# A change to a kernel

A Trainium2 kernel in raw Bass. Each change is traced through the code before it is run; then its result is given, and at the end why.

## The inputs

From the reference program:

~~~python
D_MODEL = 2048
BATCH = 1
SEQ = 256
DEPTH = 2
HEAD_DIM = 128
N_HEADS = D_MODEL // HEAD_DIM
BLOCK = 128
GRID_W = 64
ROW_WIN = 8
COL_WIN = 16
A_HEADS = N_HEADS // 2
B_HEADS = N_HEADS // 2
DIFF_QK_DIM = HEAD_DIM // 2
LAMBDA_INIT = 0.2
C_HEADS = N_HEADS // 2
C_PATTERNS = ((128, 1), (512, 4), (2048, 16))
C_GROUPS = len(C_PATTERNS)
D_HEADS = N_HEADS // 2
D_KV_HEADS = D_HEADS // 4
D_HALF_WINDOW = 128
ROPE_THETA = 500000.0
ROPE_FRACTION = 4
RMS_EPS = 1e-6
NEG_INF = -1e30
EVEN_IN_WIDTHS = (
    A_HEADS * HEAD_DIM, A_HEADS * HEAD_DIM, A_HEADS * HEAD_DIM, A_HEADS * HEAD_DIM,
    B_HEADS * 2 * DIFF_QK_DIM, B_HEADS * 2 * DIFF_QK_DIM, B_HEADS * HEAD_DIM, B_HEADS * HEAD_DIM,
)
EVEN_OUT = A_HEADS * HEAD_DIM + B_HEADS * HEAD_DIM
ODD_OUT = C_HEADS * HEAD_DIM + D_HEADS * HEAD_DIM
kernel_name = "hybrid_natten_diff_dilated_swa_encoder"
_drawn_inputs = setup_inputs
def setup_inputs(seed: int = 0) -> dict:
    key = jax.random.key(seed)
    ks = jax.random.split(key, 16)
    d = D_MODEL
    def nrm(k, shape, scale):
        return jax.random.normal(k, shape, jnp.float32) * scale
    even_in = sum(EVEN_IN_WIDTHS)
    odd_in = sum(ODD_IN_WIDTHS)
    return {
        "x": nrm(ks[0], (BATCH, SEQ, D_MODEL), 1.0),
        "l0_pre_g": 1.0 + nrm(ks[1], (d,), 0.05),
        "l0_w_in": nrm(ks[2], (d, even_in), d ** -0.5),
        "l0_rpb": nrm(ks[3], (A_HEADS, 2 * ROW_WIN - 1, 2 * COL_WIN - 1), 0.5),
        "l0_lam_q1": nrm(ks[4], (DIFF_QK_DIM,), 0.1),
        "l0_lam_k1": nrm(ks[5], (DIFF_QK_DIM,), 0.1),
        "l0_lam_q2": nrm(ks[6], (DIFF_QK_DIM,), 0.1),
        "l0_lam_k2": nrm(ks[7], (DIFF_QK_DIM,), 0.1),
        "l0_subln_g": 1.0 + nrm(ks[8], (HEAD_DIM,), 0.05),
        "l0_w_out": nrm(ks[9], (EVEN_OUT, d), EVEN_OUT ** -0.5),
        "l0_post_g": 1.0 + nrm(ks[10], (d,), 0.05),
        "l1_pre_g": 1.0 + nrm(ks[11], (d,), 0.05),
        "l1_w_in": nrm(ks[12], (d, odd_in), d ** -0.5),
        "l1_sink": nrm(ks[13], (D_HEADS,), 1.0),
        "l1_w_out": nrm(ks[14], (ODD_OUT, d), ODD_OUT ** -0.5),
        "l1_post_g": 1.0 + nrm(ks[15], (d,), 0.05),
    }
def setup_inputs(seed=0):
    import zlib
    import numpy as np
    out = dict(_drawn_inputs(seed))
    spreads = {}
    factors = {'l1_sink': 8.0}
    for name, (base, spread) in spreads.items():
        noise = np.random.default_rng([zlib.crc32(name.encode()), seed]).standard_normal(out[name].shape)
        drawn = base * np.exp(spread * noise) if base else spread * noise
        out[name] = jnp.asarray(drawn.astype(out[name].dtype))
    for name, factor in factors.items():
        out[name] = (out[name] * factor).astype(out[name].dtype)
    return out
~~~

## The kernel

This version passes the check below. Parts that the changes do not touch are left out, as marked.

~~~python
from contextlib import ExitStack
import math
import numpy as np
import concourse.bass as bass
from concourse import mybir
ALU = mybir.AluOpType
ACT = mybir.ActivationFunctionType
AX_X = mybir.AxisListType.X
F32 = mybir.dt.float32
F32R = mybir.dt.float32r
P = 128
SEQ = 256
D_MODEL = 2048
NT = SEQ // P
KT = D_MODEL // P
NB = 512
CK = 4
CHUNKS = KT // CK
HEAD = 128
UH = NB // HEAD
BODY = 3 * CHUNKS
RAW = 4
SPLIT = 3
NEG = -1.0e30
EPS = 1e-6
OUT_BLOCKS = D_MODEL // NB
GRID_W = 64
ROWS = SEQ // GRID_W
RPB_R, RPB_C = 15, 31
SCALE = HEAD ** -0.5
SCALE_B = (HEAD // 2) ** -0.5
LAMBDA_INIT = 0.2
BODIES = (5, 8)
LAYER_CHUNKS = [n * BODY + CHUNKS + OUT_BLOCKS * CHUNKS for n in BODIES]
CHUNK0 = (0, LAYER_CHUNKS[0])
ALL_CHUNKS = sum(LAYER_CHUNKS)
OUT_ORDER = ([(0, c) for c in range(3)] + [(1, c) for c in range(3)] + [(0, 3), (1, 3)]
             + [(2, c) for c in range(4)] + [(3, c) for c in range(4)])
OUT_SET = (1, 2, 0, 1)
GATE_SLOTS = (0, 1, 2, 4)
TURN_SLOTS = (1, 2, 3, 5)
OUT_SLOTS = tuple(CHUNKS + OUT_ORDER.index((n, 3)) + 1 for n in range(OUT_BLOCKS))
PROJ0 = (0, 3 * BODIES[0] + 1)
CONST_COLS = {}
_at = 0
for _name, _n in (("ident", P), ("mask_a", SEQ), ("mask_w", NT * SEQ), ("mask_g1", P), ("mask_g2", P),
                  ("mask_d", NT * SEQ), ("cos0", 256), ("sin0", 256), ("cos1", 256), ("sin1", 256)):
    CONST_COLS[_name] = (_at, _n)
    _at += _n
CONST_N = _at
class Unit:
    def __init__(self, kind, layer, body, index, step=0, mask=None):
        self.kind, self.layer, self.mask = kind, layer, mask
        self.step = step
        self.body = body + step
        self.index = index + step
        self.heads = 8 if kind == "D" else UH
    def head(self, j):
        return 4 * self.index + j
    def plain(self, j):
        return self.head(j) - (2 * UH if self.layer else 0)
    def diff(self, j):
        return self.head(j) - 2 * UH
    def at(self, j):
        return 5 + 2 * j if self.kind == "D" else 6 + 4 * j
    def stages(self, h, *offsets):
        return [j for j in range(self.heads) if h - self.at(j) in offsets]
ATTENTION = [
    ("A", 0, 1, 0, 2, None), ("B", 0, 3, 2, 2, None),
    ("W", 1, 1, 4, 2, "mask_w"), ("G", 1, 3, 6, 2, "mask_g1"), ("G", 1, 5, 8, 2, "mask_g2"),
    ("D", 1, 7, 10, 1, "mask_d"),
]
def build(nc, weights, x_nat, x_perm, consts, pre_g, post_g, rpb, lam, subln, sink, out):
    with ExitStack() as ctx:
        def sb(name, shape, dt=F32):
            return ctx.enter_context(nc.sbuf_tensor(name, shape, dt))
        def sem(name):
            return ctx.enter_context(nc.semaphore(name))
        raw = sb("raw", [P, RAW, CK * NB])
        w_hi = sb("w_hi", [P, SPLIT, CK * NB], F32R)
        w_lo = sb("w_lo", [P, SPLIT, CK * NB], F32R)
        act_hi = sb("act_hi", [P, KT, SEQ], F32R)
        act_lo = sb("act_lo", [P, KT, SEQ], F32R)
        unit = sb("unit", [P, 3, NT, NB])
        mix = sb("mix", [P, NT, D_MODEL])
        resid = sb("resid", [P, NT, D_MODEL])
        qT = sb("qT", [P, UH * SEQ])
        kT = sb("kT", [P, UH * SEQ])
        scores = sb("scores", [P, 2, NT * SEQ])
        probs = sb("probs", [P, 2, NT * SEQ])
        pT = sb("pT", [P, 2 * SEQ])
# ... lines 92 to 135 left out
        acc = [[ctx.enter_context(nc.psum_tensor(f"acc{s}_{t}", [P, NB], F32)) for t in range(NT)]
               for s in range(3)]
        bank = [ctx.enter_context(nc.psum_tensor(f"bank_{n}", [P, NB], F32)) for n in ("x", "y")]
        X, Y = bank
        names = ("consts_in x_in bias_in vecs_in resid_in postg_in out_sent "
                 "hi_ready lo_ready chunk_used proj_ready roped rope_a "
                 "turn_full turn_hi turn_taken qk_full qk_ready "
                 "s_full masked maxed negm_ready probs_ready sink_ready "
                 "map0_full map1_full map0_max map1_max map0_neg map1_neg map0_exp map1_exp b_inv b_w b_scaled "
                 "pt_full pt_ready o_full o_squared o_taken unit_done "
                 "m_new m_diff m_exp m_wsum m_rsum m_old m_scaled "
                 "pre_sq pre_sum pre_var pre_std pre_rdy lam_p lam_s lam_e lam_rdy bias_rdy negsink_rdy "
                 "y_sq y_scaled y_part y_sum y_var y_std y_rdy x_new "
                 "rs_v rs_s rs_rdy tanh_done gate_u gate_done").split()
        S = {n: sem(n) for n in names}
        landed = [sem(f"landed{i}") for i in range(RAW)]
        def const(name):
            a, n = CONST_COLS[name]
            return cst[:, a:a + n]
        ident = const("ident")
        def loops(eng, layer):
            yield None, 0, 0
            for kind, lay, body, index, count, mask in ATTENTION:
                if lay != layer:
                    continue
                if count == 1:
                    yield Unit(kind, lay, body, index, 0, mask), body, 0
                else:
                    with eng.Fori(0, count) as i:
                        yield Unit(kind, lay, body, index, i, mask), body, i
        block = ctx.enter_context(nc.Block())
        @block.sync
        def _(sp):
            for g in range(RAW):
                sp.dma_start(raw[:, g, :], weights[g]).then_inc(landed[g], 16)
            with sp.Fori(1, ALL_CHUNKS // RAW) as n:
                src = [sp.snap(n * RAW + r) for r in range(RAW)]
                free = [sp.snap(n * RAW + r - RAW + 1) for r in range(RAW)]
                for r in range(RAW):
                    sp.wait_ge(S["lo_ready"], free[r])
                    sp.dma_start(raw[:, r, :], weights[bass.ds(src[r], 1)].rearrange("a p n -> p (a n)")).then_inc(
                        landed[r], 16)
            for n in range(OUT_BLOCKS):
                cols = slice(n * NB, (n + 1) * NB)
                sp.wait_ge(S["x_new"], NT * (OUT_BLOCKS + n + 1))
                sp.dma_start(out[:, cols].rearrange("(t p) n -> p t n", p=P), resid[:, :, cols]).then_inc(S["out_sent"], 16)
            sp.wait_ge(S["out_sent"], 16 * OUT_BLOCKS)
        @block.gpsimd
        def _(pool):
            for t in range(NT):
                pool.dma_start(resid[:, t, :], x_nat[t * P:(t + 1) * P, :]).then_inc(S["x_in"], 16)
            pool.dma_start(cst[:, :], consts).then_inc(S["consts_in"], 16)
            pool.dma_start(preg[:, :, :], pre_g).then_inc(S["vecs_in"], 16)
            pool.dma_start(lamv[:, :, :].rearrange("p a b -> p (a b)"), lam.partition_broadcast(P)).then_inc(S["vecs_in"], 16)
            for t in range(NT):
                pool.dma_start(subg[:, t, :], subln.partition_broadcast(P)).then_inc(S["vecs_in"], 16)
            pool.dma_start(sinkb[:, :], sink.partition_broadcast(P)).then_inc(S["vecs_in"], 16)
            for t in range(NT):
                for half in range(2):
                    r = 2 * t + half
                    for h in range(8):
                        src = bass.AP(rpb.tensor, h * RPB_R * RPB_C + (7 - r) * RPB_C + 15 - (GRID_W - 1),
                                      [[1, GRID_W], [RPB_C, ROWS], [1, GRID_W]])
                        at = (h * NT + t) * SEQ
                        pool.dma_start(bias_in[half * 64:half * 64 + 64, at:at + SEQ].rearrange(
                            "p (j k) -> p j k", j=ROWS), src).then_inc(S["bias_in"], 16)
            pool.dma_start(postg[:, :], post_g[0].partition_broadcast(P)).then_inc(S["postg_in"], 16)
            def rotate(u, k, blk, cols, group):
                width = group // 4
                n_groups = NT * cols // group
                if cols == NB:
                    v = unit[:, blk, :, :].rearrange("p t (g c) -> p (t g) c", c=group)
                    view = lambda a: a.rearrange("p (g c) -> p g c", c=width)
                else:
                    v = unit[:, blk, :, 0:cols].rearrange("p t (g c) -> p t g c", c=group)
                    view = lambda a: a.rearrange("p (t g c) -> p t g c", t=NT, c=width)
                n = n_groups * width
                cos, sin = const(f"cos{u.layer}"), const(f"sin{u.layer}")
                if cols != NB:
                    sl = lambda a: a.rearrange("p (t g c) -> p t g c", t=NT, c=width)[:, :, 0:cols // group, :]
                    cos, sin = sl(cos), sl(sin)
                else:
                    cos, sin = view(cos), view(sin)
                rc, rs = view(rope_c[:, 0:n]), view(rope_s[:, 0:n])
                h = width // 2
                idx = (slice(None),) * (2 if cols == NB else 3)
                first, second, whole = idx + (slice(0, h),), idx + (slice(h, width),), idx + (slice(0, width),)
                count = 2 * (u.index - 2) + k
                pool.tensor_tensor(rc, v[whole], cos, ALU.mult).then_inc(S["rope_a"], 1)
                pool.tensor_tensor(rs[first], v[second], sin[first], ALU.mult).then_inc(S["rope_a"], 1)
                pool.tensor_tensor(rs[second], v[first], sin[second], ALU.mult).then_inc(S["rope_a"], 1)
                pool.wait_ge(S["rope_a"], 3 * count + 3)
                pool.tensor_tensor(v[whole], rc, rs, ALU.add).then_inc(S["roped"], 1)
            pool.wait_ge(S["consts_in"], 16)
            for layer in range(2):
                for u, _, _ in loops(pool, layer):
                    if u is None or u.kind == "A":
                        continue
                    turns = ((0, NB), (1, NB), (2, 2 * HEAD)) if u.kind == "D" else ((0, NB), (1, NB))
                    for k, (blk, cols) in enumerate(turns):
                        pool.wait_ge(S["proj_ready"], PROJ0[layer] + 3 * u.body - 2 + k)
                        pool.wait_ge(S["roped"], 2 * (u.index - 2) + k)
                        rotate(u, k, blk, cols, HEAD // 2 if layer == 0 else HEAD)
                if layer == 0:
                    pool.wait_ge(S["masked"], 2 * UH)
                    for t in range(NT):
                        pool.dma_start(resid[:, t, :], x_perm[t * P:(t + 1) * P, :]).then_inc(S["resid_in"], 16)
                    pool.wait_ge(S["y_scaled"], OUT_BLOCKS)
                    pool.dma_start(postg[:, :], post_g[1].partition_broadcast(P)).then_inc(S["postg_in"], 16)
        @block.tensor
        def _(pe):
            def half_chunk(g, buf, half, tiles, first):
                if half == 0:
                    pe.wait_ge(S["lo_ready"], g + 1)
                for kk in (2 * half, 2 * half + 1):
                    kt = first + kk
                    for t in range(NT):
                        sl = slice(t * P, (t + 1) * P)
                        cols = slice(kk * NB, (kk + 1) * NB)
                        for n, (a, w) in enumerate(((act_hi, w_hi), (act_hi, w_lo), (act_lo, w_hi))):
                            m = nc.tensor.matmul(tiles[t][:, :], a[:, kt, sl], w[:, buf, cols],
                                                 start=(kt == 0 and n == 0), stop=(kt == KT - 1 and n == 2))
                if half == 1:
                    m.then_inc(S["chunk_used"], 1)
            def turn(f, srcs):
                if f >= 2:
                    pe.wait_ge(S["turn_taken"], f - 1)
                for n, src in enumerate(srcs):
                    m = nc.tensor.transpose(bank[f % 2][:, n * P:(n + 1) * P], src, ident)
                m.then_inc(S["turn_full"], 1)
            def turn_x(layer, k):
                if layer == 1:
                    if k % 2 == 0:
                        pe.wait_ge(S["x_new"], 2 * (k // 2 + 1))
                turn(16 * layer + k, [resid[:, t, kt * P:(kt + 1) * P] for kt in (2 * k, 2 * k + 1) for t in range(NT)])
            def turn_mix(layer, c, f):
                if f == 0:
                    pe.wait_ge(S["gate_done"], 4 * layer + c + 1)
                k = 2 * c + f
                turn(16 * layer + 8 + k,
                     [mix[:, t, kt * P:(kt + 1) * P] for kt in (2 * k, 2 * k + 1) for t in range(NT)])
            def qk_fills(u, fills):
                for f in fills:
                    if u.kind == "D":
                        blk, h0 = ((0, 0), (0, 2), (1, 0), (1, 2), (2, 0))[f]
                        need = (1, 1, 2, 2, 3)[f]
                    else:
                        blk, h0 = ((0, 0), (0, 2), (1, 0), (1, 2))[f]
                        need = (1, 1, 2, 2)[f]
                    if f == 0:
                        pe.wait_ge(S["turn_taken"], 16 * u.layer + 8)
                        pe.wait_ge(S["o_taken"], u.head(0))
                    if f >= 2:
                        pe.wait_ge(S["qk_ready"], 4 * u.index + f - 1)
                    if u.kind == "A":
                        pe.wait_ge(S["proj_ready"], PROJ0[0] + 3 * (u.body - 1) + need)
                    else:
                        pe.wait_ge(S["roped"], 2 * (u.index - 2) + need)
                    for n, (h, t) in enumerate(((h0, 0), (h0, 1), (h0 + 1, 0), (h0 + 1, 1))):
                        m = nc.tensor.transpose(bank[f % 2][:, n * P:(n + 1) * P],
                                                unit[:, blk, t, h * HEAD:(h + 1) * HEAD], ident)
                    m.then_inc(S["qk_full"], 1)
            def score(u, j):
                q = qT[:, :] if j < UH else unit_out_flat
                jq, jk = j % UH, (j // UH if u.kind == "D" else j)
                pe.wait_ge(S["qk_ready"], 4 * u.index + (5 if u.kind == "D" else 4))
                if j > 0:
                    pe.wait_ge(S["masked"], u.plain(j))
                for t in range(NT):
                    lhs = q[:, jq * SEQ + t * P:jq * SEQ + (t + 1) * P]
# ... lines 306 to 312 left out
            def score_map(u, j, c):
                if c == 0:
                    pe.wait_ge(S["qk_ready"], 4 * u.index + 4)
                    if j > 0:
                        pe.wait_ge(S["map0_exp"], u.diff(j))
                else:
                    if j > 0:
                        pe.wait_ge(S["o_taken"], u.head(j))
                rows = slice(64 * c, 64 * c + 64)
                for t in range(NT):
# ... lines 323 to 326 left out
            def turn_probs(u, j):
                p = probs[:, j % 2, :]
                pe.wait_ge(S["probs_ready"], u.head(j) + 1)
                if j > 0:
                    pe.wait_ge(S["o_taken"], u.head(j))
                for t in range(NT):
                    for k in range(1 if u.kind == "G" else NT):
                        w, at = (P, t * P) if u.kind == "G" else (SEQ, k * SEQ + t * P)
                        m = nc.tensor.transpose(X[:, at:at + P], p[:, t * w + k * P:t * w + (k + 1) * P], ident)
                m.then_inc(S["pt_full"], 1)
            def weigh(u, j):
                pe.wait_ge(S["pt_ready"], u.head(j) + 1)
                if j == 0:
                    pe.wait_ge(S["proj_ready"], PROJ0[u.layer] + 3 * u.body)
                col = 2 * HEAD + (j // UH) * HEAD if u.kind == "D" else j * HEAD
                for t in range(NT):
                    if u.kind == "G":
                        m = nc.tensor.matmul(X[:, t * P:(t + 1) * P], pT[:, t * P:(t + 1) * P],
                                             unit[:, 2, t, col:col + HEAD], start=True, stop=True)
                    else:
                        for k in range(NT):
                            m = nc.tensor.matmul(X[:, t * P:(t + 1) * P], pT[:, k * SEQ + t * P:k * SEQ + (t + 1) * P],
                                                 unit[:, 2, k, col:col + HEAD], start=(k == 0), stop=(k == NT - 1))
                m.then_inc(S["o_full"], 1)
            def attention(u, h):
                if u is None:
                    return
                if u.kind == "D":
                    if h in (2, 3, 4):
# ... lines 356 to 368 left out
                for j in u.stages(h, 3):
                    turn_probs(u, j)
            pe.wait_ge(S["consts_in"], 16)
            pe.wait_ge(S["x_in"], 16 * NT)
            for layer in range(2):
                turn_x(layer, 0)
                turn_x(layer, 1)
                for u, b, i in loops(pe, layer):
                    for h in range(2 * BODY):
                        s, half = divmod(h, 2)
                        blk, c = divmod(s, CHUNKS)
                        if u is None and h < 8:
                            if 1 <= h <= 6:
                                turn_x(layer, h + 1)
                            pe.wait_ge(S["turn_taken"], 16 * layer + h + 1)
                        attention(u, h)
                        if c == 0 and half == 0:
                            if u is not None:
                                pe.wait_ge(S["proj_ready"], PROJ0[layer] + 3 * (b + i) + blk - 2)
                            elif layer == 1:
                                pe.wait_ge(S["y_scaled"], (3, 4, 2)[blk])
                        half_chunk(CHUNK0[layer] + BODY * (b + i) + s, (CHUNK0[layer] + s) % SPLIT,
                                   half, acc[blk], c * CK)
                B = BODIES[layer]
                g0 = CHUNK0[layer] + BODY * B
                for s in range(CHUNKS + len(OUT_ORDER)):
                    n, c = (-1, s) if s < CHUNKS else OUT_ORDER[s - CHUNKS]
                    tiles = acc[0 if n < 0 else OUT_SET[n]]
                    for half in range(2):
                        if half == 1 and s in TURN_SLOTS:
                            k = TURN_SLOTS.index(s)
                            if k == 0:
                                pe.wait_ge(S["o_taken"], (16, 48)[layer])
                            turn_mix(layer, k, 0)
                            turn_mix(layer, k, 1)
                        if half == 0 and c == 0:
                            if n < 3:
                                pe.wait_ge(S["proj_ready"], PROJ0[layer] + 3 * B + n - 1)
                            else:
                                pe.wait_ge(S["y_scaled"], OUT_BLOCKS * layer + 1)
                        if half == 0 and s >= CHUNKS:
                            pe.wait_ge(S["turn_taken"], 16 * layer + 8 + 2 * (c + 1))
                        half_chunk(g0 + s, (g0 + s) % SPLIT, half, tiles, c * CK)
        @block.scalar
        def _(act):
            def split_hi(at, i=0):
                if at >= ALL_CHUNKS:
                    return
                act.wait_ge(landed[at % RAW], 16 * (at // RAW + 1) + (16 * BODY // RAW) * i)
                if at >= SPLIT:
                    act.wait_ge(S["chunk_used"], at + BODY * i - SPLIT + 1)
                nc.scalar.activation(w_hi[:, at % SPLIT, :], raw[:, at % RAW, :], ACT.Copy).then_inc(S["hi_ready"], 1)
            def take(chunks, blk, dst):
                act.wait_ge(S["chunk_used"], chunks)
                for t in range(NT):
                    m = nc.scalar.activation(dst[:, t, :], acc[blk][t][:, :], ACT.Copy, scale=pre_r[:, t:t + 1])
                m.then_inc(S["proj_ready"], 1)
            def exps(u, j):
                act.wait_ge(S["negm_ready"], u.plain(j) + 1)
                if j >= 2:
                    act.wait_ge(S["pt_full"], u.head(j) - 1)
                if j == 0:
                    act.wait_ge(S["unit_done"], u.index)
                    act.wait_ge(S["pt_full"], u.head(0))
                w = P if u.kind == "G" else SEQ
                for t in range(NT):
                    m = nc.scalar.activation(probs[:, j % 2, t * w:(t + 1) * w], scores[:, j % 2, t * w:(t + 1) * w],
                                             ACT.Exp, bias=negm[:, 2 * j + t:2 * j + t + 1],
                                             accum_out=usum[:, 2 * j + t:2 * j + t + 1])
                m.then_inc(S["probs_ready"], 1)
                if u.kind == "D":
                    nc.scalar.activation(sinke[:, 2 * j:2 * j + 2], negm[:, 2 * j:2 * j + 2], ACT.Exp,
                                         bias=sinkb[:, j:j + 1]).then_inc(S["sink_ready"], 1)
            def exps_map(u, j, c):
                act.wait_ge(S[f"map{c}_neg"], u.diff(j) + 1)
                act.wait_ge(S["probs_ready"], u.head(j))
                for t in range(NT):
                    m = nc.scalar.activation(scores[:, c, t * SEQ:(t + 1) * SEQ], bank[1 - c][:, t * SEQ:(t + 1) * SEQ],
                                             ACT.Exp, bias=bneg[:, c, t:t + 1], scale=SCALE_B,
                                             accum_out=bsum[:, c, t:t + 1])
                m.then_inc(S[f"map{c}_exp"], 1)
            def attention(u, h):
                if u is None:
                    return
                if u.kind == "B":
                    for j in u.stages(h, 4):
                        act.wait_ge(S["o_full"], u.head(j) + 1)
                        act.wait_ge(S["o_squared"], u.diff(j))
                        if j == 0:
                            act.wait_ge(S["unit_done"], u.index)
                        for t in range(NT):
                            m = nc.scalar.activation(sqo[:, t * P:(t + 1) * P], X[:, t * P:(t + 1) * P], ACT.Square,
                                                     accum_out=usum[:, 2 * j + t:2 * j + t + 1])
                        m.then_inc(S["o_squared"], 1)
                    for j in u.stages(h, 1):
                        exps_map(u, j, 0)
                        exps_map(u, j, 1)
                else:
                    for j in u.stages(h, 1):
                        exps(u, j)
                if u.kind == "G" and h == 2 * BODY - 1:
                    act.wait_ge(S["m_diff"], u.index - 5)
                    nc.scalar.activation(wexp[:, :, :], dexp[:, :, :], ACT.Exp).then_inc(S["m_exp"], 1)
            def turned(f, layer):
# ... lines 473 to 484 left out
            def pre_squares(layer, t):
                if layer == 1 and t == 0:
                    act.wait_ge(S["gate_done"], CHUNKS)
                    act.wait_ge(S["x_new"], NT * OUT_BLOCKS)
                if t == 1:
                    act.wait_ge(S["pre_sq"], 2 * layer + 1)
                for n, junk in enumerate((scores_flat, probs_flat)):
                    m = nc.scalar.activation(junk, resid[:, t, n * 1024:(n + 1) * 1024], ACT.Square,
                                             accum_out=pre_ss[:, t, n:n + 1])
                m.then_inc(S["pre_sq"], 1)
# ... lines 495 to 498 left out
            for layer in range(2):
                turned(16 * layer, layer)
                turned(16 * layer + 1, layer)
                for u, b, i in loops(act, layer):
                    for s in range(BODY):
                        if s % CHUNKS == 0 and (u is not None or s > 0):
# ... lines 505 to 507 left out
                            if u is not None and s == 0:
                                act.wait_ge(S["o_full"], u.head(0))
                            if u is not None and s > 0:
                                act.wait_ge(S["qk_full"], 4 * u.index + s // 2)
                            take(CHUNK0[layer] + BODY * (b + i) + s, blk, unit[:, blk, :, :])
                        if u is None and 1 <= 2 * s <= 6:
                            turned(16 * layer + 2 * s + 1, layer)
                        attention(u, 2 * s)
                        split_hi(CHUNK0[layer] + BODY * b + s + 2, i)
                        if u is None and 1 <= 2 * s + 1 <= 6:
                            turned(16 * layer + 2 * s + 2, layer)
                        attention(u, 2 * s + 1)
                        if u is None and s in (1, 2):
                            pre_squares(layer, s - 1)
                        if u is None and s == 3:
                            act.wait_ge(S["pre_var"], layer + 1)
                            nc.scalar.activation(std[:, :], var[:, :], ACT.Sqrt).then_inc(S["pre_std"], 1)
                g0 = CHUNK0[layer] + BODY * BODIES[layer]
                for s in range(CHUNKS + len(OUT_ORDER) + 1):
                    if s == 0:
                        act.wait_ge(S["o_full"], (16, 48)[layer])
                        take(g0, 2, unit[:, 2, :, :])
                        if layer == 0:
                            act.wait_ge(S["rs_v"], 1)
                            nc.scalar.activation(bstd[:, :], row_sum[:, 16:32], ACT.Sqrt).then_inc(S["rs_s"], 1)
                    if s == CHUNKS:
                        take(g0 + CHUNKS, 0, unit_out)
                    if s in OUT_SLOTS:
                        n = OUT_SLOTS.index(s)
                        done = OUT_BLOCKS * layer + n
                        act.wait_ge(S["chunk_used"], g0 + s)
                        act.wait_ge(S["y_sq"], done)
                        for t in range(NT):
                            m = nc.scalar.activation(probs[:, t, :], acc[OUT_SET[n]][t][:, :], ACT.Square,
                                                     accum_out=y_ss[:, t, n:n + 1])
                        m.then_inc(S["y_sq"], 1)
                    if s in GATE_SLOTS:
                        c = GATE_SLOTS.index(s)
                        if c == 0:
                            act.wait_ge(S["unit_done"], (4, 11)[layer])
                        else:
                            act.wait_ge(S["gate_u"], CHUNKS * layer + c)
                        src = unit_out_flat if c == 3 else unit[:, c, :, :].rearrange("p t n -> p (t n)")
                        if c >= 2:
                            act.wait_ge(S["proj_ready"], PROJ0[layer] + 3 * BODIES[layer] + c - 2)
                        nc.scalar.activation(scores_flat, src, ACT.Tanh, scale=0.5).then_inc(S["tanh_done"], 1)
                    split_hi(g0 + s + 2) if s < CHUNKS + len(OUT_ORDER) else None
                    if s in TURN_SLOTS:
                        c = TURN_SLOTS.index(s)
                        turned(16 * layer + 8 + 2 * c, layer)
                        turned(16 * layer + 9 + 2 * c, layer)
                act.wait_ge(S["y_var"], layer + 1)
                nc.scalar.activation(std[:, :], var[:, :], ACT.Sqrt).then_inc(S["y_std"], 1)
        @block.vector
        def _(dve):
            def split_lo(at, i=0):
                if at >= ALL_CHUNKS:
                    return
                dve.wait_ge(S["hi_ready"], at + BODY * i + 1)
                nc.vector.tensor_tensor(w_lo[:, at % SPLIT, :], raw[:, at % RAW, :],
                                        w_hi[:, at % SPLIT, :].bitcast(F32), ALU.subtract).then_inc(S["lo_ready"], 1)
# ... lines 569 to 582 left out
            def take_qk(u, f):
                dve.wait_ge(S["qk_full"], 4 * u.index + f + 1)
                if u.kind == "D":
                    dst = (qT[:, 0:NB], qT[:, NB:2 * NB], unit_out_flat[:, 0:NB], unit_out_flat[:, NB:2 * NB],
                           kT[:, 0:NB])[f]
                else:
                    dst = (qT, kT)[f // 2][:, (f % 2) * NB:(f % 2 + 1) * NB]
                nc.vector.tensor_copy(dst, bank[f % 2][:, :]).then_inc(S["qk_ready"], 1)
            def mask_and_max(u, j):
                w = P if u.kind == "G" else SEQ
                dve.wait_ge(S["s_full"], u.plain(j) + 1)
                if u.kind == "A" and j == 0:
                    dve.wait_ge(S["bias_rdy"], 1)
                dve.wait_ge(S["probs_ready"], u.head(j) - 1 if j else u.head(0))
                dst = scores[:, j % 2, 0:NT * w]
                if u.kind == "G":
# ... lines 599 to 617 left out
            def max_map(u, j, c):
                dve.wait_ge(S[f"map{c}_full"], u.diff(j) + 1)
                nc.vector.reduce_max(bmax[:, c, :], bank[1 - c][:, :].rearrange("p (t n) -> p t n", t=NT),
                                     AX_X).then_inc(S[f"map{c}_max"], 1)
                dve.wait_ge(S[f"map{c}_max"], u.diff(j) + 1)
                nc.vector.tensor_scalar(bneg[:, c, :], bmax[:, c, :], -SCALE_B, None, ALU.mult).then_inc(
                    S[f"map{c}_neg"], 1)
            def combine(u, j):
                n = u.diff(j)
                dve.wait_ge(S["map0_exp"], n + 1)
                dve.wait_ge(S["map1_exp"], n + 1)
# ... lines 629 to 636 left out
                dve.wait_ge(S["b_scaled"], n + 1)
                dve.wait_ge(S["pt_full"], u.head(j) - 1 if j else u.head(0))
                for t in range(NT):
                    sl = slice(t * SEQ, (t + 1) * SEQ)
                    m = nc.vector.scalar_tensor_tensor(probs[:, j % 2, sl], scores[:, 1, sl], bw[:, t:t + 1],
                                                       scores[:, 0, sl], ALU.mult, ALU.add)
                m.then_inc(S["probs_ready"], 1)
            def take_pT(u, j):
                dve.wait_ge(S["pt_full"], u.head(j) + 1)
                dve.wait_ge(S["o_full"], u.head(j))
                n = SEQ if u.kind == "G" else 2 * SEQ
                nc.vector.tensor_copy(pT[:, 0:n], X[:, 0:n]).then_inc(S["pt_ready"], 1)
            def take_out(u, j):
                dve.wait_ge(S["o_full"], u.head(j) + 1)
                src = X[:, 0:NT * HEAD].rearrange("p (t d) -> p t d", t=NT)
                if u.kind == "G":
                    dst = unit_out[:, :, j * HEAD:(j + 1) * HEAD]
                elif u.kind == "D":
                    dst = mix[:, :, 2 * NB + j * HEAD:2 * NB + (j + 1) * HEAD]
                elif u.kind == "W":
                    dst = mix[:, :, bass.ds(NB * u.step + j * HEAD, HEAD)]
                else:
                    dst = mix[:, :, bass.ds(NB * u.index + j * HEAD, HEAD)]
                if u.kind == "B":
                    dve.wait_ge(S["o_squared"], u.diff(j) + 1)
                    nc.vector.tensor_tensor(dst, src, subg[:, :, :], ALU.mult).then_inc(S["o_taken"], 1)
                else:
                    nc.vector.tensor_scalar(dst, src, 1.0, None, ALU.mult).then_inc(S["o_taken"], 1)
            def close(u):
                if u.kind in ("A", "B"):
                    nc.vector.tensor_scalar(row_sum[:, bass.ds(8 * u.index, 8)], usum[:, 0:8], 1.0, None, ALU.mult).then_inc(S["unit_done"], 1)
                elif u.kind == "W":
                    nc.vector.tensor_scalar(row_sum[:, bass.ds(8 * u.step, 8)], usum[:, 0:8], 1.0, None, ALU.mult)
                    nc.vector.tensor_scalar(cneg[:, bass.ds(u.step, 1), :], negm[:, 0:8].rearrange("p (a n) -> p a n", a=1),
                                            1.0, None, ALU.mult).then_inc(S["unit_done"], 1)
                elif u.kind == "D":
                    dve.wait_ge(S["sink_ready"], 8)
                    nc.vector.tensor_tensor(row_sum[:, 16:32], usum[:, :], sinke[:, :], ALU.add).then_inc(S["unit_done"], 1)
                else:
                    n = u.index - 6
                    old_neg = cneg[:, bass.ds(u.step, 1), :].rearrange("p a n -> p (a n)")
                    total = row_sum[:, bass.ds(8 * u.step, 8)]
# ... lines 679 to 686 left out
                    nc.vector.tensor_tensor(total, total, wexp[:, 0, :], ALU.mult).then_inc(S["m_wsum"], 1)
                    dve.wait_ge(S["o_taken"], u.head(UH))
                    for t in range(NT):
                        old = mix[:, t, bass.ds(NB * u.step, NB)].rearrange("p (h d) -> p h d", h=UH)
                        new = unit_out[:, t, :].rearrange("p (h d) -> p h d", h=UH)
                        w = [wexp[:, k, :].rearrange("p (h t) -> p t h", t=NT)[:, t, :].unsqueeze(2).to_broadcast([P, UH, HEAD])
                             for k in range(2)]
                        nc.vector.tensor_tensor(old, old, w[0], ALU.mult)
# ... lines 695 to 699 left out
                    for t in range(NT):
                        old = mix[:, t, bass.ds(NB * u.step, NB)]
                        m = nc.vector.tensor_tensor(old, old, unit_out[:, t, :], ALU.add)
                    m.then_inc(S["unit_done"], 1)
            def attention(u, h):
                if u is None:
                    return
                if u.kind == "D":
                    fills = {2: (0, 1), 3: (2, 3), 4: (4,)}.get(h, ())
# ... lines 709 to 756 left out
            for layer in range(2):
# ... lines 758 to 777 left out
                        if layer == 0 and u is None and s == 6:
                            dve.wait_ge(S["bias_in"], 16 * 32)
                            dve.wait_ge(S["consts_in"], 16)
                            for g in range(8 * NT):
                                turned_keys, keys = (v[:, g * SEQ:(g + 1) * SEQ].rearrange("p (j k) -> p j k", j=ROWS)
                                                     for v in (bias_in, bias_a))
                                mask = const("mask_a").rearrange("p (j k) -> p j k", j=ROWS)
                                m = nc.vector.tensor_tensor(keys, turned_keys[:, :, ::-1], mask, ALU.add)
                            m.then_inc(S["bias_rdy"], 1)
                g0 = CHUNK0[layer] + BODY * BODIES[layer]
                for s in range(CHUNKS + len(OUT_ORDER) + 1):
                    if s == 0:
                        dve.wait_ge(S["unit_done"], (4, 11)[layer])
                        n = 16 if layer == 0 else 32
                        m = nc.vector.tensor_scalar(row_sum[:, 0:n], row_sum[:, 0:n], 2.0, None, ALU.mult)
                        if layer == 0:
                            up = (0.5 * (1.0 - LAMBDA_INIT)) ** -2
                            m = nc.vector.tensor_scalar(row_sum[:, 16:32], row_sum[:, 16:32], up / HEAD, up * EPS,
                                                        ALU.mult, ALU.add)
                        m.then_inc(S["rs_v"], 1)
                        dve.wait_ge(S["rs_v"], layer + 1)
                        m = nc.vector.reciprocal(row_scale[:, 0:n], row_sum[:, 0:n])
                        if layer == 0:
                            dve.wait_ge(S["rs_s"], 1)
                            m = nc.vector.reciprocal(row_scale[:, 16:32], bstd[:, :])
                        m.then_inc(S["rs_rdy"], 1)
                    if s in OUT_SLOTS:
                        n = OUT_SLOTS.index(s)
                        if n == 0:
                            dve.wait_ge(S["postg_in"], 16 * (layer + 1))
# ... lines 808 to 812 left out
                    if s in GATE_SLOTS:
                        gate(layer, GATE_SLOTS.index(s))
                    split_lo(g0 + s + 2) if s < CHUNKS + len(OUT_ORDER) else None
                    if s in TURN_SLOTS:
                        c = TURN_SLOTS.index(s)
                        turned(16 * layer + 8 + 2 * c, layer)
                        turned(16 * layer + 9 + 2 * c, layer)
# ... lines 820 to 840 left out
    def window(half):
        q = tok.reshape(NT, P).T
        ok = np.abs(q[:, :, None] - tok[None, None]) <= half
        return np.where(ok, f(0), f(NEG)).reshape(P, NT * SEQ)
# ... lines 845 to 847 left out
    for layer, (half, groups, order) in enumerate(((8, 8, np.arange(SEQ)), (16, 4, tok))):
# ... lines 849 to 855 left out
def token_order():
    return np.arange(SEQ).reshape(16, 4, 4).transpose(2, 1, 0).reshape(-1)
def in_blocks():
    a = [[base + 512 * u for base in (0, 1024, 2048)] for u in range(2)]
    b = [[base + 512 * u for base in (4096, 5120, 6144)] for u in range(2)]
    first = sum(a + b, []) + [3072, 3584, 7168, 7680]
    c = [[base + 1024 * g + 512 * u for base in (0, 3072, 6144)] for g in range(3) for u in range(2)]
    second = sum(c, []) + [10240, 10752, 11264] + [9216, 9728, 11776, 12288]
    return first, second
def pack_weights(w_ins, w_outs):
    packed = np.empty((ALL_CHUNKS, P, CK, NB), np.float32)
    g = 0
    for w_in, w_out, starts in zip(w_ins, w_outs, in_blocks()):
        places = [(w_in, s, c) for s in starts for c in range(CHUNKS)]
        places += [(w_out, n * NB, c) for n, c in OUT_ORDER]
        for w, s, c in places:
            packed[g] = w[c * CK * P:(c + 1) * CK * P, s:s + NB].reshape(CK, P, NB).transpose(1, 0, 2)
            g += 1
    return packed.reshape(ALL_CHUNKS, P, CK * NB)
def kernel(**inputs):
# ... lines 876 to 895 left out
    args = [nc.dram_tensor(k, v.shape, mybir.dt.from_np(v.dtype), kind="ExternalInput").ap() for k, v in arrays.items()]
    out = nc.dram_tensor("out_0", (SEQ, D_MODEL), F32, kind="ExternalOutput").ap()
# ... lines 898 to 903 left out
~~~

## The check

Each version is built for the chip and then run in the instruction-level simulator with its race detector on. The run must end, and the outputs must be finite and agree with the reference within bounds. A version can fail by a data race, a semaphore race, a deadlock, NaN or inf, wrong values, a read of memory that it has not written, or a refusal by the build. The simulator fills memory that was never written with NaN and refuses most reads of bytes that still belong to an earlier tile.

## Change 1, to the kernel above

~~~diff
--- before.py
+++ after.py
@@ -30,6 +30,8 @@
 SCALE = HEAD ** -0.5
 SCALE_B = (HEAD // 2) ** -0.5
 LAMBDA_INIT = 0.2
+CREDIT = 1
+CREDITED = ("o_full", "o_taken", "pt_full", "probs_ready", "unit_done", "o_squared", "roped")
 BODIES = (5, 8)
 LAYER_CHUNKS = [n * BODY + CHUNKS + OUT_BLOCKS * CHUNKS for n in BODIES]
 CHUNK0 = (0, LAYER_CHUNKS[0])
@@ -40,6 +42,8 @@
 GATE_SLOTS = (0, 1, 2, 4)
 TURN_SLOTS = (1, 2, 3, 5)
 OUT_SLOTS = tuple(CHUNKS + OUT_ORDER.index((n, 3)) + 1 for n in range(OUT_BLOCKS))
+HEADS = (16, 48)
+UNITS = (4, 11)
 PROJ0 = (0, 3 * BODIES[0] + 1)
 CONST_COLS = {}
 _at = 0
@@ -56,11 +60,11 @@
         self.index = index + step
         self.heads = 8 if kind == "D" else UH
     def head(self, j):
-        return 4 * self.index + j
+        return CREDIT + UH * self.index + j
     def plain(self, j):
-        return self.head(j) - (2 * UH if self.layer else 0)
+        return UH * self.index + j - (2 * UH if self.layer else 0)
     def diff(self, j):
-        return self.head(j) - 2 * UH
+        return UH * self.index + j - 2 * UH
     def at(self, j):
         return 5 + 2 * j if self.kind == "D" else 6 + 4 * j
     def stages(self, h, *offsets):
@@ -76,6 +80,7 @@
             return ctx.enter_context(nc.sbuf_tensor(name, shape, dt))
         def sem(name):
             return ctx.enter_context(nc.semaphore(name))
+        credit = sb("credit", [P, len(CREDITED)])
         raw = sb("raw", [P, RAW, CK * NB])
         w_hi = sb("w_hi", [P, SPLIT, CK * NB], F32R)
         w_lo = sb("w_lo", [P, SPLIT, CK * NB], F32R)
@@ -182,6 +187,8 @@
             sp.wait_ge(S["out_sent"], 16 * OUT_BLOCKS)
         @block.gpsimd
         def _(pool):
+            for n, name in enumerate(CREDITED):
+                pool.memset(credit[:, n:n + 1], 0.0).then_inc(S[name], CREDIT)
             for t in range(NT):
                 pool.dma_start(resid[:, t, :], x_nat[t * P:(t + 1) * P, :]).then_inc(S["x_in"], 16)
             pool.dma_start(cst[:, :], consts).then_inc(S["consts_in"], 16)
@@ -234,7 +241,7 @@
                     turns = ((0, NB), (1, NB), (2, 2 * HEAD)) if u.kind == "D" else ((0, NB), (1, NB))
                     for k, (blk, cols) in enumerate(turns):
                         pool.wait_ge(S["proj_ready"], PROJ0[layer] + 3 * u.body - 2 + k)
-                        pool.wait_ge(S["roped"], 2 * (u.index - 2) + k)
+                        pool.wait_ge(S["roped"], CREDIT + 2 * (u.index - 2) + k)
                         rotate(u, k, blk, cols, HEAD // 2 if layer == 0 else HEAD)
                 if layer == 0:
                     pool.wait_ge(S["masked"], 2 * UH)
@@ -290,7 +297,7 @@
                     if u.kind == "A":
                         pe.wait_ge(S["proj_ready"], PROJ0[0] + 3 * (u.body - 1) + need)
                     else:
-                        pe.wait_ge(S["roped"], 2 * (u.index - 2) + need)
+                        pe.wait_ge(S["roped"], CREDIT + 2 * (u.index - 2) + need)
                     for n, (h, t) in enumerate(((h0, 0), (h0, 1), (h0 + 1, 0), (h0 + 1, 1))):
                         m = nc.tensor.transpose(bank[f % 2][:, n * P:(n + 1) * P],
                                                 unit[:, blk, t, h * HEAD:(h + 1) * HEAD], ident)
@@ -398,7 +405,7 @@
                         if half == 1 and s in TURN_SLOTS:
                             k = TURN_SLOTS.index(s)
                             if k == 0:
-                                pe.wait_ge(S["o_taken"], (16, 48)[layer])
+                                pe.wait_ge(S["o_taken"], CREDIT + HEADS[layer])
                             turn_mix(layer, k, 0)
                             turn_mix(layer, k, 1)
                         if half == 0 and c == 0:
@@ -428,7 +435,7 @@
                 if j >= 2:
                     act.wait_ge(S["pt_full"], u.head(j) - 1)
                 if j == 0:
-                    act.wait_ge(S["unit_done"], u.index)
+                    act.wait_ge(S["unit_done"], CREDIT + u.index)
                     act.wait_ge(S["pt_full"], u.head(0))
                 w = P if u.kind == "G" else SEQ
                 for t in range(NT):
@@ -453,9 +460,9 @@
                 if u.kind == "B":
                     for j in u.stages(h, 4):
                         act.wait_ge(S["o_full"], u.head(j) + 1)
-                        act.wait_ge(S["o_squared"], u.diff(j))
+                        act.wait_ge(S["o_squared"], CREDIT + u.diff(j))
                         if j == 0:
-                            act.wait_ge(S["unit_done"], u.index)
+                            act.wait_ge(S["unit_done"], CREDIT + u.index)
                         for t in range(NT):
                             m = nc.scalar.activation(sqo[:, t * P:(t + 1) * P], X[:, t * P:(t + 1) * P], ACT.Square,
                                                      accum_out=usum[:, 2 * j + t:2 * j + t + 1])
@@ -525,7 +532,7 @@
                 g0 = CHUNK0[layer] + BODY * BODIES[layer]
                 for s in range(CHUNKS + len(OUT_ORDER) + 1):
                     if s == 0:
-                        act.wait_ge(S["o_full"], (16, 48)[layer])
+                        act.wait_ge(S["o_full"], CREDIT + HEADS[layer])
                         take(g0, 2, unit[:, 2, :, :])
                         if layer == 0:
                             act.wait_ge(S["rs_v"], 1)
@@ -544,7 +551,7 @@
                     if s in GATE_SLOTS:
                         c = GATE_SLOTS.index(s)
                         if c == 0:
-                            act.wait_ge(S["unit_done"], (4, 11)[layer])
+                            act.wait_ge(S["unit_done"], CREDIT + UNITS[layer])
                         else:
                             act.wait_ge(S["gate_u"], CHUNKS * layer + c)
                         src = unit_out_flat if c == 3 else unit[:, c, :, :].rearrange("p t n -> p (t n)")
@@ -658,7 +665,7 @@
                 else:
                     dst = mix[:, :, bass.ds(NB * u.index + j * HEAD, HEAD)]
                 if u.kind == "B":
-                    dve.wait_ge(S["o_squared"], u.diff(j) + 1)
+                    dve.wait_ge(S["o_squared"], CREDIT + u.diff(j) + 1)
                     nc.vector.tensor_tensor(dst, src, subg[:, :, :], ALU.mult).then_inc(S["o_taken"], 1)
                 else:
                     nc.vector.tensor_scalar(dst, src, 1.0, None, ALU.mult).then_inc(S["o_taken"], 1)
@@ -787,7 +794,7 @@
                 g0 = CHUNK0[layer] + BODY * BODIES[layer]
                 for s in range(CHUNKS + len(OUT_ORDER) + 1):
                     if s == 0:
-                        dve.wait_ge(S["unit_done"], (4, 11)[layer])
+                        dve.wait_ge(S["unit_done"], CREDIT + UNITS[layer])
                         n = 16 if layer == 0 else 32
                         m = nc.vector.tensor_scalar(row_sum[:, 0:n], row_sum[:, 0:n], 2.0, None, ALU.mult)
                         if layer == 0:
~~~

### Trace

1. The diff, hunk by hunk.
 - Constants: adds `CREDIT = 1` and the tuple `CREDITED`, which names seven semaphores.
 - Adds `HEADS` and `UNITS`, with the old literals (16, 48) and (4, 11).
 - `Unit.head` becomes `CREDIT + UH * self.index + j`; `plain` and `diff` are rewritten without `head`.
 - `sb("credit", [P, len(CREDITED)])`: a new SBUF tensor, 7 fp32 per partition.
 - gpsimd block: seven `pool.memset` instructions, each adding 1 to one credited semaphore.
 - `roped` waits in the gpsimd block and in `qk_fills` gain `CREDIT`.
 - PE wait on `o_taken` before `turn_mix` gains it.
 - ScalarE waits: `unit_done` in `exps`; `o_squared` and `unit_done` in B; `o_full` at the tail; `unit_done` at the gates.
 - VectorE waits: `o_squared` in `take_out`; `unit_done` at the tail.

2. `plain` and `diff`. With UH = 512 // 128 = 4, the old `plain(j)` was 4*index + j minus 8 in layer 1, and the new one is the same. `diff` gives 4*index + j - 8: for B index 2, j 0, it is 0 in both versions. So `s_full`, `masked`, `negm_ready` and the `map*` semaphores keep their numbers, and they receive no credit. These match.

3. The credit tensor. It takes 28 bytes a partition, a small growth; the full sum cannot be formed because lines 92 to 135 are left out. Each memset writes its own column and nothing reads them. GpSimd may write SBUF. No operand here is unlawful on the printed lines.

4. Can an engine's own increment be confused with the credit? A printed wait at 1 on each credited semaphore is examined.
 - `o_taken`: PE waits `u.head(0)` = 1 in `qk_fills` for unit 0, before it fills the qk banks, so VectorE's first `take_out` follows the credit.
 - `o_full`: `take_pT` waits `o_full >= u.head(0)` = 1 before `pt_ready`, and PE's `weigh` waits on `pt_ready`.
 - `pt_full`: `exps` waits `u.head(0)` = 1 before it raises `probs_ready`, and `turn_probs` follows that.
 - `probs_ready`: `mask_and_max` waits `u.head(0)` = 1 before `exps` can go.
 - `unit_done`: `exps` waits `CREDIT + 0` = 1 before the first `close` has its sums.
 - `o_squared`: ScalarE waits `CREDIT + u.diff(0)` = 1 before its first increment.
 - `roped`: Pool waits `CREDIT + 0` = 1 before `rotate`.
 Each value 1 can thus be met only by the memset. No semaphore race is visible here.

5. `roped` in numbers. B index 2: Pool waits 1, then 2 for k = 1; each `rotate` adds one, so after two it reads 3. PE's need = 1 waits 1 + 0 + 1 = 2, and need = 2 waits 3. For D, index 10: base 1 + 16 = 17, then 18, 19, 20. `count` in `rotate` remains `2 * (u.index - 2) + k` and is used only against `rope_a`, which has no credit. That is consistent.

6. Now every printed use of `u.head`, since all of them moved by one. Are all the semaphores waited on with it in `CREDITED`?
 - `qk_fills`, `score_map`, `turn_probs`, `close`: `o_taken`, credited.
 - `turn_probs`, `exps_map`, `mask_and_max`: `probs_ready`, credited.
 - `exps`, `take_pT`, `combine`: `pt_full`, credited.
 - `take_pT`, `take_out`, ScalarE's B stage, `act.wait_ge(S["o_full"], u.head(0))`: `o_full`, credited.
 - `weigh`: `pe.wait_ge(S["pt_ready"], u.head(j) + 1)`. The tuple reads `("o_full", "o_taken", "pt_full", "probs_ready", "unit_done", "o_squared", "roped")`, and `pt_ready` is not among them. No hunk touches `weigh`.

7. Following that wait for unit A, index 0, j = 0. `head(0)` = 1, so PE waits for `pt_ready >= 2`. The printed increment is `take_pT`'s `nc.vector.tensor_copy(pT[:, 0:n], X[:, 0:n]).then_inc(S["pt_ready"], 1)`, one per head. The semaphore begins at 0.
 - `exps(0)` raises `probs_ready` from 1 to 2; `turn_probs(0)` waits `head(0) + 1` = 2 and passes, and raises `pt_full` from 1 to 2.
 - `take_pT(0)` waits `pt_full >= 2` and `o_full >= 1`; both hold. It raises `pt_ready` from 0 to 1.
 - `weigh(0)` waits for 2 and has 1.

8. Can a second `take_pT` supply the missing count? `take_pT(1)` waits `o_full >= u.head(1)` = 2. `o_full` holds the credit of 1, and its next increment is the last matmul of `weigh(0)`, which PE has not reached. It also waits `pt_full >= 3`, which needs `turn_probs(1)`; that waits `o_taken >= u.head(1)` = 2, which needs `take_out(0)`, and that waits `o_full >= u.head(0) + 1` = 2. Both paths return to `weigh(0)`, whatever the order of stages in the left-out parts of `attention`.

9. Does any unprinted line rescue it? Parts of PE's and VectorE's `attention` are left out. The diff changes no such line, and the old wait was 4*index + j + 1 against one increment per head, which matches `take_pT` alone. Nothing added in the diff increments `pt_ready`.

10. Remaining places. At the tail, `o_full` is awaited at 1 + 16 and 1 + 48, matching 16 and 48 heads plus the credit. `unit_done` at 5 and 12 matches 4 and 11 units plus the credit. In `close` for G, `u.head(UH)` is 1 + 4*index + 4, right for `o_taken`. These counts are sound but are never reached.

11. Does a race come first? Before the stall, PE, ScalarE and VectorE run the first body and then unit A up to its first head. No wait was removed on that way, and step 4 shows each credited gate still held to its former event. VectorE stays at `take_out(0)` or before; ScalarE stops when `chunk_used` no longer rises; `sp` stops on `lo_ready`. All engines then stand still.

12. Weighing: `weigh(0)` of unit 0 waits for `pt_ready` at 2, while the only step that could raise it to 2 needs `weigh(0)`. This is certain on every schedule and comes in the first attention unit, ahead of any wrong value. The forecast is a deadlock.

Verdict before the run: it deadlocks (chance of passing: 2 in 100).

### Result

The version deadlocked.

~~~text
DeadlockException: Deadlock detected!
simulate(): machine quiescent with 9 timeline(s) still parked — deadlock:
  Core 0: DVE waits for PE, PE waits for DVE.
  The program has branches, so an instruction said to be still to come may never run.
  Core 0: DVE is stuck at I-7689 (FusedRegOps, just before kernel.py:671): o_full (Sem137) is 1 and must be >= 2. PE I-925 (Matmult, kernel.py:355) would add 1, but comes 4 instructions after I-921, where PE is stuck; 27 more instructions would add to it.
  Core 0: PE is stuck at I-921 (EventSemaphore, just before kernel.py:355): pt_ready (Sem136) is 1 and must be >= 2. DVE I-6256 (TensorCopy, kernel.py:655) adds 1 on each pass of its loop, and DVE is stuck in that loop at I-7689; 27 more instructions would add to it.
  Core 0: ACT is stuck at I-5059 (Activation, kernel.py:442): negm_ready (Sem121) is 1 and must be >= 2. DVE I-6245 (TensorScalarPtr, kernel.py:624) adds 1 on each pass of its loop, and DVE is stuck in that loop at I-7689; 23 more instructions would add to it.
  Core 0: SP is stuck at I-7629 (FusedRegOps, just before kernel.py:181): lo_ready (Sem108) is 19 and must be >= 20. DVE I-6203 (TensorTensor, kernel.py:574) adds 1 on each pass of its loop, and DVE is stuck in that loop at I-7689; 121 more instructions would add to it.
  Core 0: PL is stuck at I-7631 (FusedRegOps, just before kernel.py:231): proj_ready (Sem110) is 4 and must be >= 7. ACT I-5006 (Activatio
~~~

## Trying a fix

Steps 6 to 8 found it: PE is stuck at I-921 in `weigh` with `pt_ready` 1 against 2, and DVE at I-7689 with `o_full` 1 against 2. `pt_ready` has no credit, so its wait must drop `CREDIT`; no other printed wait has this slip.

~~~diff
--- before.py
+++ after.py
@@ -343,5 +343,5 @@
                 m.then_inc(S["pt_full"], 1)
             def weigh(u, j):
-                pe.wait_ge(S["pt_ready"], u.head(j) + 1)
+                pe.wait_ge(S["pt_ready"], u.head(j) + 1 - CREDIT)
                 if j == 0:
                     pe.wait_ge(S["proj_ready"], PROJ0[u.layer] + 3 * u.body)
~~~

The wait becomes 4*index + j + 1, which is the number it had before the change, against one `take_pT` increment per head. The first `weigh` passes at 1 and the circle with `o_full` opens. No instruction or memory is added. What remains is a left-out wait on one of the seven credited semaphores that lacks the credit: it would pass one event early and show as a race. The printed counts all agree, so a pass is likely. Chance of passing: 87 in 100.

The patched version passed the check.

The run confirms the cause: with the wait back at its old count the check passes; the patched version was not run on a chip. The patch cures the fault and gives up nothing of the change, whose tuple never named `pt_ready`. "its wait must drop `CREDIT`" is too strong: by the code, a credit for `pt_ready` in `CREDITED` would also match it. No run showed the race that the forecast feared in left-out lines.

## Why change 1 failed

The rule is arithmetic from the code: a shifted threshold needs an equally shifted count, or a wait that takes the shift out again. Before the change `head(0)` was 0, so the same line in `weigh` asked for 1, which the first `take_pT` supplies. A chip would hang too (not run), since the Trainium skill's page on debugging hangs names unsatisfiable semaphore waits as a cause.

The trace in hindsight. The trace's forecast was right. Steps 6 to 8 decided it: the list of semaphores used with `u.head`, the count 1 against 2, and the closed path through `o_full`.

Step 11 has one false statement: "ScalarE stops when `chunk_used` no longer rises". ScalarE is stuck on `negm_ready`, which is 1 and must be at least 2, because VectorE stopped before the second head's maximum. The same step's `lo_ready` for SP is right: 19 against 20.

Step 9 partly rested on left-out lines of `attention`. The message settles that doubt: it names the `TensorCopy` on VectorE, stuck in its loop, and 27 more instructions as what adds to `pt_ready`. Together they are 28 instructions, one per head of the six entries in `ATTENTION` (4 + 4 + 4 + 4 + 4 + 8), which fits `take_pT` as the only source. The trace named no second fault, and the patched version, which alters only the wait in `weigh`, passed.

To carry over. When a shared index helper such as `head` gains an offset, list every semaphore whose wait uses it and check that each one also receives the extra increment, or that its wait takes the offset out again; work the first head's threshold against the increments that can arrive before it.
